# Running LayerNorm sum folded into the depthwise-convolution stage, with an earlier mean and variance and small engine and ordering moves

A Trainium2 kernel in Tile, reviewed for correctness before it was run.

## The reference

~~~python
import jax, jax.numpy as jnp
from jax import lax
import numpy as np
D_MODEL = 1024
BATCH = 1
SEQ = 1024
DEPTH = 1
CHUNK = 64
D_SHORT = D_MODEL
D_CONF = D_MODEL
SHORT_K = 3
CONF_K = 31
D_FF = -(-8 * D_MODEL // (3 * 256)) * 256
N_MOD = 6
EPS = 1e-6
LN_EPS = 1e-5
SPLITS = (D_SHORT, 2 * D_SHORT, 3 * D_SHORT,
          3 * D_SHORT + D_CONF, 3 * D_SHORT + 2 * D_CONF,
          3 * D_SHORT + 2 * D_CONF + D_MODEL)
D_IN = 3 * D_SHORT + 2 * D_CONF + 2 * D_MODEL
kernel_name = 'hybrid_shortconv_conformer_gated_block'
def rms_norm(x, g):
    xf = x.astype(jnp.float32)
    y = xf * lax.rsqrt(jnp.mean(xf * xf, axis=-1, keepdims=True) + EPS)
    return (y * g.astype(jnp.float32)).astype(x.dtype)
def layer_norm(x, g, b):
    xf = x.astype(jnp.float32)
    mu = jnp.mean(xf, axis=-1, keepdims=True)
    var = jnp.mean(jnp.square(xf - mu), axis=-1, keepdims=True)
    y = (xf - mu) * lax.rsqrt(var + LN_EPS)
    return (y * g.astype(jnp.float32) + b.astype(jnp.float32)).astype(x.dtype)
def causal_dwconv(u, w):
    k, ch = w.shape
    return lax.conv_general_dilated(
        u, w.astype(u.dtype)[:, None, :], window_strides=(1,), padding=[(k - 1, 0)],
        dimension_numbers=('NWC', 'WIO', 'NWC'), feature_group_count=ch)
def setup_inputs(seed: int = 0) -> dict:
    key = jax.random.key(seed)
    ks = jax.random.split(key, 20)
    n = jax.random.normal
    d = D_MODEL
    return {
        'x': n(ks[0], (BATCH, SEQ, d), jnp.float32),
        'c': n(ks[1], (BATCH, d), jnp.float32),
        'w_ada': n(ks[2], (DEPTH, d, N_MOD * d), jnp.float32) * (0.5 * d ** -0.5),
        'b_ada': n(ks[3], (DEPTH, N_MOD * d), jnp.float32) * 0.02,
        'norm_mix_g': 1.0 + 0.05 * n(ks[4], (DEPTH, d), jnp.float32),
        'w_in': n(ks[5], (DEPTH, d, D_IN), jnp.float32) * d ** -0.5,
        'conv_short_w': n(ks[6], (DEPTH, SHORT_K, D_SHORT), jnp.float32) * SHORT_K ** -0.5,
        'w_short_out': n(ks[7], (DEPTH, D_SHORT, d), jnp.float32) * D_SHORT ** -0.5,
        'conv_conf_w': n(ks[8], (DEPTH, CONF_K, D_CONF), jnp.float32) * CONF_K ** -0.5,
        'conv_conf_b': n(ks[9], (DEPTH, D_CONF), jnp.float32) * 0.02,
        'conf_ln_g': 1.0 + 0.05 * n(ks[10], (DEPTH, D_CONF), jnp.float32),
        'conf_ln_b': n(ks[11], (DEPTH, D_CONF), jnp.float32) * 0.02,
        'w_conf_out': n(ks[12], (DEPTH, D_CONF, d), jnp.float32) * D_CONF ** -0.5,
        'w_o': n(ks[13], (DEPTH, d, d), jnp.float32) * d ** -0.5,
        'norm_ffn_g': 1.0 + 0.05 * n(ks[14], (DEPTH, d), jnp.float32),
        'w_ffn_in': n(ks[15], (DEPTH, d, 2 * D_FF), jnp.float32) * d ** -0.5,
        'w_ffn_out': n(ks[16], (DEPTH, D_FF, d), jnp.float32) * D_FF ** -0.5,
        'final_norm_g': 1.0 + 0.05 * n(ks[17], (d,), jnp.float32),
    }
def reference(x, c, w_ada, b_ada, norm_mix_g, w_in, conv_short_w, w_short_out,
              conv_conf_w, conv_conf_b, conf_ln_g, conf_ln_b, w_conf_out, w_o,
              norm_ffn_g, w_ffn_in, w_ffn_out, final_norm_g):
    for l in range(DEPTH):
        mod = jax.nn.silu(c) @ w_ada[l] + b_ada[l]
        sh1, sc1, g1, sh2, sc2, g2 = jnp.split(mod[:, None, :], N_MOD, axis=-1)
        h = rms_norm(x, norm_mix_g[l]) * (1.0 + sc1) + sh1
        proj = jnp.einsum('bsd,de->bse', h, w_in[l])
        b_s, c_s, v_s, v_c, gl_c, gate_br = jnp.split(proj, SPLITS[:-1], axis=-1)
        y_a = b_s * causal_dwconv(c_s * v_s, conv_short_w[l])
        y_a = jnp.einsum('bsc,cd->bsd', y_a, w_short_out[l])
        u = v_c * jax.nn.sigmoid(gl_c)
        u = causal_dwconv(u, conv_conf_w[l]) + conv_conf_b[l]
        u = jax.nn.silu(layer_norm(u, conf_ln_g[l], conf_ln_b[l]))
        y_b = jnp.einsum('bsc,cd->bsd', u, w_conf_out[l])
        g_a, g_b = jnp.split(jax.nn.sigmoid(gate_br), 2, axis=-1)
        mix = jnp.einsum('bsd,de->bse', g_a * y_a + g_b * y_b, w_o[l])
        x = x + g1 * mix
        h2 = rms_norm(x, norm_ffn_g[l]) * (1.0 + sc2) + sh2
        a, bgate = jnp.split(jnp.einsum('bsd,df->bsf', h2, w_ffn_in[l]), 2, axis=-1)
        x = x + g2 * jnp.einsum('bsf,fd->bsd', jax.nn.silu(a) * bgate, w_ffn_out[l])
    return rms_norm(x, final_norm_g)
_drawn_inputs = setup_inputs
def setup_inputs(seed=0):
    import zlib
    import numpy as np
    out = dict(_drawn_inputs(seed))
    spreads = {}
    factors = {'norm_mix_g': 3.012,
     'conv_conf_b': 25.169,
     'conf_ln_g': 46.514,
     'conf_ln_b': 64.0,
     'norm_ffn_g': 4.231}
    for name, (base, spread) in spreads.items():
        noise = np.random.default_rng([zlib.crc32(name.encode()), seed]).standard_normal(out[name].shape)
        drawn = base * np.exp(spread * noise) if base else spread * noise
        out[name] = __import__('jax').numpy.asarray(drawn.astype(out[name].dtype))
    for name, factor in factors.items():
        out[name] = (out[name] * factor).astype(out[name].dtype)
    return out
~~~

## The kernel before

This version passed the check below.

~~~python
from contextlib import ExitStack
import numpy as np
import concourse.bass as bass
import concourse.tile as tile
from concourse import mybir
from concourse._compat import with_exitstack
F32 = mybir.dt.float32
F32R = mybir.dt.float32r
AF = mybir.ActivationFunctionType
ALU = mybir.AluOpType
P = 128
D = 1024
T = 1024
H = 512
KC = D // P
DFF = 2816
FC = DFF // P
SK = 3
CK = 31
EPS = 1e-6
LN_EPS = 1e-5
V_GMIX, V_GFFN, V_GFIN, V_LNG, V_LNB, V_CB = (8 * i for i in range(6))
V_SW = 48
V_CW = V_SW + SK * KC
V_ADA = V_CW + CK * KC
NV = V_ADA + 48
ADA_ORDER = [b for k in range(KC) for b in (8 + k, k)] + list(range(16, 48))
LEAD = 7
X1_AT = 2
AHEAD = 2
PAIRS = [
    ("p", 0), ("g", ("b", 2), ("b", 3)), ("p", 1), ("u", 3), ("q", 0), ("g", ("b", 4), ("b", 5)), ("p", 2), ("u", 4),
    ("p", 3), ("g", ("b", 6), ("b", 7)), ("q", 2), ("u", 5), ("p", 4), ("g", ("a", 0), ("a", 1)), ("p", 5), ("u", 6),
    ("q", 4), ("p", 6), ("p", 7), ("u", 7), ("q", 6), ("g", ("a", 2), ("a", 3)),
    ("g", ("a", 4), ("a", 5)), ("g", ("a", 6), ("a", 7)),
]
CONV_READS = 66
NORM_AT = 2
LAG = 2
POOL_LAST = (0, 3, 5)
PRODUCTS = "1265734"
GROUP, GROUPS = 3, 3
REST = 2 * GROUP * GROUPS
PIECES = [(0, 512), (512, 256), (768, 256)]
FILL = 264
@with_exitstack
def block_kernel(ctx: ExitStack, tc: tile.TileContext, xT, c, vecs, ada, w_first, w_plain, w_duals,
                 w_short, w_conf, w_o, w_fi, w_fo, w_last, outT):
    nc = tc.nc
    def pool(name, bufs, **kw):
        return ctx.enter_context(tc.tile_pool(name=name, bufs=bufs, **kw))
    def open_pool(name, bufs, stack=None, **kw):
        p = tc.tile_pool(name=name, bufs=bufs, reuse_waits="tile", **kw)
        return p, (stack.enter_context(p) if stack else p.__enter__())
    def close(*pools):
        for p, _ in reversed(pools):
            p.__exit__(None, None, None)
    cp = pool("const", 1)
    fill = pool("fill", 1)
    tp = pool("t", 58)
    rawp = pool("raw", 3)
    whp = pool("wh", 3)
    wlp = pool("wl", 3)
    psp = pool("ps", 6, space=bass.MemoryType.PSUM)
    ps2p = pool("ps2", 2, space=bass.MemoryType.PSUM)
    dram = pool("scratch", 1, space=bass.MemoryType.DRAM)
    gsp = pool("gs", 6)
    phase_1 = [open_pool("uc", 8), open_pool("diff", 1)]
    ucp, diffp = (p for _, p in phase_1)
    rawbp = pool("raw_b", 2, side="right")
    def ps_tile(name):
        return psp.tile([P, H], F32, tag="ps", name=name)
    def ps2_tile(name):
        return ps2p.tile([P, H], F32, tag="ps2", name=name)
    def hl_tile(name, dt=F32R):
        return tp.tile([P, H], dt, tag="t", name=name)
    def s_tile(name, dt=F32):
        return hl_tile(name, dt)
    def g_tile(name):
        return gsp.tile([P, H], F32, tag="gs", name=name)
    def f32(t):
        return t.bitcast(F32)
    halves = (slice(0, H), slice(H, T))
    nc.gpsimd.memset(fill.tile([P, FILL], F32, name="fill"), 0.0)
    vec = cp.tile([P, NV], F32, name="vec")
    cs = cp.tile([P, D], F32, name="cs")
    ones = cp.tile([P, P], F32, name="ones")
    nc.vector.memset(ones, 1.0)
    eps1 = cp.tile([P, 1], F32, name="eps1")
    nc.vector.memset(eps1, EPS)
    eps2 = cp.tile([P, 1], F32, name="eps2")
    nc.vector.memset(eps2, LN_EPS)
    mod = cp.tile([P, 48], F32, name="mod")
    aff1 = cp.tile([P, KC], F32, name="aff1")
    aff2 = cp.tile([P, KC], F32, name="aff2")
    wsum = cp.tile([P, CK // 2 * KC], F32, name="wsum")
    def col(base, k):
        return vec[:, base + k : base + k + 1]
    def modc(i):
        return mod[:, i : i + 1]
    raws = [rawp] * 3 + [rawbp] * 2
    def raw_tile(n=1024):
        raws.append(raws.pop(0))
        return raws[-1].tile([P, 1024], F32, tag="raw", name="raw")[:, :n]
    def load(src, n=1024):
        raw = raw_tile(n)
        nc.sync.dma_start(raw, src)
        return raw
    def weights(src, n=1024, after=(), lo_engine=nc.vector):
        return split_w(load(src, n), n, after, lo_engine)
    def split_w(raw, n, after=(), lo_engine=nc.vector):
        wh = whp.tile([P, 1024], F32R, tag="wh", name="wh")[:, :n]
        wl = wlp.tile([P, 1024], F32R, tag="wl", name="wl")[:, :n]
        with ExitStack() as order:
            for ins in after:
                order.enter_context(tc.issue_after(ins))
            nc.scalar.copy(wh, raw)
            lo_engine.tensor_tensor(wl, raw, f32(wh), ALU.subtract)
        return wh, wl
    def dual_units(mats, n, early=False, eng=nc.vector):
        a = {}
        def get(*blocks):
            for b in blocks:
                a[b] = load(mats[("11", "12", "21", "22").index(b)], n)
        def unit(m):
            if early:
                get(*{"1": ("11",), "2": ("12",), "6": ("21", "22", "11"), "3": ("12",), "4": ("22",)}.get(m, ()))
            elif m == "1":
                get("11", "12", "21", "22")
            if m in "12":
                return split_w(a["1" + m], n, (), eng)
            if m == "6":
                a["s1"] = a["22"] if early else raw_tile(n)
                eng.tensor_tensor(a["s1"], a["21"], a["22"], ALU.add)
                eng.tensor_tensor(a["21"], a["21"], a["11"], ALU.add)
                eng.tensor_tensor(a["11"], a["11"], a["s1"], ALU.add)
            elif m == "3":
                eng.tensor_tensor(a["12"], a["12"], a["11"], ALU.add)
            return split_w(a[{"6": "11", "5": "s1", "7": "21", "3": "12", "4": "22"}[m]], n, (), eng)
        return {m: (lambda m=m: unit(m)) for m in PRODUCTS}
    plan = [(w_first[k], LEAD * P) for k in range(KC)]
    plan += [(w_plain[0], 1024)]
    for d in range(len(PAIRS) // 2):
        units = dual_units([w_duals[d, m] for m in range(4)], 1024, eng=nc.gpsimd)
        plan += [units[m] for m in PRODUCTS]
    plan += [(w_short[k], 1024, (), nc.gpsimd) for k in range(KC)]
    plan += [(w[k], 1024) for w in (w_conf, w_o) for _ in range(2) for k in range(KC)]
    ready = []
    def next_w(ahead=AHEAD):
        fetch(ahead + 1)
        return ready.pop(0)
    def fetch(n):
        while plan and len(ready) < n:
            unit = plan.pop(0)
            ready.append(unit() if callable(unit) else weights(*unit))
    def modulation(i, raw=None):
        b = ADA_ORDER[i]
        if raw is None:
            raw = load(ada[i])
        else:
            nc.sync.dma_start(raw, ada[i])
        nc.vector.tensor_tensor_reduce(
            out=raw, in0=raw, in1=cs, scale=1.0, scalar=col(V_ADA, b),
            op0=ALU.mult, op1=ALU.add, accum_out=modc(b),
        )
    def affine(dst, k, sc, g):
        nc.vector.scalar_tensor_tensor(
            out=dst[:, k : k + 1], in0=modc(sc + k), scalar=1.0, in1=col(g, k),
            op0=ALU.add, op1=ALU.mult,
        )
    def mm3(outs, wsl, w, xs, first, last, again=False):
        wh, wl = w[0][:, wsl], w[1][:, wsl]
        for ps, (xh, xl) in zip(outs, xs):
            nc.tensor.matmul(ps, wh, xh, start=first, stop=False, skip_group_check=again)
            nc.tensor.matmul(ps, wh, xl, start=False, stop=False, skip_group_check=again)
        for ps, (xh, _) in zip(outs, xs):
            mm3.ins = nc.tensor.matmul(ps, wl, xh, start=False, stop=last, skip_group_check=again).ins
    def col_block(w, act, hs, name):
        outs = [ps_tile(f"{name}{h}") for h in hs]
        for k in range(KC):
            mm3(outs, slice(k * P, k * P + P), w, [act[k][h] for h in hs], k == 0, k == KC - 1)
        return outs
    def product(banks, m, t, evac=None, between=None, y_tile=ps2_tile):
        w = next_w()
        b = {"1": "x", "6": "x", "7": "x", "4": "x", "2": "y", "5": "z", "3": "z"}[m]
        n = len(t)
        for p in range(2):
            if m in "125":
                banks[b, p] = (y_tile if b == "y" else ps_tile)(b)
            ps = banks[b, p]
            for k in range(n):
                c0 = (p * n + k) * P
                mm3([ps], slice(c0, c0 + P), w, [t[k]], m in "125" and k == 0, k == n - 1, m in "6734")
            if evac:
                evac(p, m, ps)
            if between and p == 0:
                between()
    def split(src, tile_of, name):
        hi, lo = tile_of(name + "h", dt=F32R), tile_of(name + "l", dt=F32R)
        nc.scalar.copy(hi, src)
        split.ins = nc.vector.tensor_tensor(lo, src, f32(hi), ALU.subtract).ins
        return hi, lo
    def t_pair(name):
        return hl_tile(name + "h"), hl_tile(name + "l")
    def t_split(src, hi, lo):
        nc.scalar.copy(hi, src)
        nc.vector.tensor_tensor(lo, src, f32(hi), ALU.subtract)
    def minus(out, a, b):
        nc.vector.scalar_tensor_tensor(out=out, in0=a, scalar=-1.0, in1=b, op0=ALU.mult, op1=ALU.subtract)
    def rstd_start(ss, eps, name, n=H, tile_of=g_tile):
        r, t = tile_of(name + "r")[:, :n], tile_of(name + "t")[:, :n]
        ss = ss[:, :n]
        nc.scalar.activation(t, ss, AF.Ln, bias=eps)
        exp = nc.scalar.activation(r, t, AF.Exp, scale=-0.5)
        return ss, eps, r, t, exp.ins
    def rstd_end(ss, eps, r, t, exp):
        nc.vector.scalar_tensor_tensor(out=t, in0=r, scalar=-0.5, in1=r, op0=ALU.mult, op1=ALU.mult)
        nc.vector.scalar_tensor_tensor(out=t, in0=ss, scalar=eps, in1=t, op0=ALU.add, op1=ALU.mult)
        nc.vector.scalar_tensor_tensor(out=r, in0=t, scalar=1.5, in1=r, op0=ALU.add, op1=ALU.mult)
        return r
    def rstd(*args):
        return rstd_end(*rstd_start(*args))
    def load_ln(ins):
        with tc.issue_after(ins):
            nc.scalar.activation(cp.tile([P, 1], F32, name="ln"), ones[:, :1], AF.Ln)
    def modulate(src, r, scale, shift, name):
        begin = nc.vector.scalar_tensor_tensor(out=src, in0=src, scalar=scale, in1=r, op0=ALU.mult, op1=ALU.mult)
        hi, lo = hl_tile(name + "h"), hl_tile(name + "l")
        act = nc.scalar.activation(hi, src, AF.Identity, bias=shift)
        last = nc.vector.scalar_tensor_tensor(
            out=lo, in0=src, scalar=shift, in1=f32(hi), op0=ALU.add, op1=ALU.subtract
        )
        nc.scalar.activation(src, src, AF.Identity, bias=shift)
        modulate.ins = begin.ins, act.ins, last.ins
        return hi, lo
    def first_operands(act, n=2):
        return [(next_w(), act(k)) for k in range(n)]
    def row_blocks(act, n, name, ops=(), unit=lambda k: next_w()):
        outs = [(ps_tile if o < 6 else ps2_tile)(f"{name}{o}") for o in range(n)]
        ops = list(ops)
        for k in range(KC):
            if k == len(ops):
                xs = act(k)
                ops.append((unit(k), xs))
            if k == KC - 2:
                continue
            for o in range(n):
                for kk in range(KC - 2, KC) if k == KC - 1 else (k,):
                    w, xs = ops[kk]
                    mm3([outs[o]], slice(o * P, o * P + P), w, [xs], kk == 0, kk == KC - 1)
        return outs
    x = {}
    def squares_x(h):
        for k in range(KC):
            x[k, h] = s_tile(f"x{k}{h}")
            nc.sync.dma_start(x[k, h], xT[k, :, halves[h]])
            sq = g_tile("sq")
            nc.scalar.activation(sq, x[k, h], AF.Square, scale=1.0 / 32.0)
            if k == 0:
                acc = sq
            else:
                eng = nc.gpsimd if h else nc.vector
                eng.tensor_tensor(acc, acc, sq, ALU.add)
        return acc
    def norm_start(acc, name, n=H, tile_of=g_tile, ss_tile=ps_tile):
        ss = ss_tile("ss")
        nc.tensor.matmul(ss[:, :n], ones, acc, start=True, stop=True)
        return rstd_start(ss, eps1, name, n, tile_of)
    u = []
    gate_dram = {(b, j): dram.tile([P, T], F32, name=f"gate_{b}{j}") for b in "ab" for j in range(KC)}
    def uc_tile(name, n=T + CK - 1, dt=F32):
        return ucp.tile([P, T + CK - 1], dt, tag="uc", name=name)[:, :n]
    def u_tile(j):
        t = uc_tile(f"u{j}")
        nc.gpsimd.memset(t[:, : CK - 1], 0.0)
        return t
    def glu(j, h, gl, vc):
        if h == 0:
            u.append(u_tile(j))
        sig = g_tile("sig")
        nc.scalar.activation(sig, gl, AF.Sigmoid)
        nc.vector.tensor_tensor(u[j][:, CK - 1 + h * H : CK - 1 + (h + 1) * H], vc, sig, ALU.mult)
    def gate(b, j, h, ps):
        sig = g_tile("sig")
        nc.scalar.activation(sig, ps, AF.Sigmoid)
        nc.scalar.dma_start(gate_dram[b, j][:, halves[h]], sig)
    hT = [[None, None] for _ in range(KC)]
    rx_0 = rstd_end(*norm_start(squares_x(0), "rx0"))
    nc.sync.dma_start(cs, c.to_broadcast([P, D]))
    nc.sync.dma_start(vec, vecs)
    silu = nc.scalar.activation(cs, cs, AF.Silu)
    load_ln(silu.ins)
    def lead_w(k):
        return weights(w_first[k], LEAD * P, modulate.ins[:1], nc.gpsimd if k > X1_AT + 2 else nc.vector)
    def act_x(k, h):
        nonlocal rx_1
        if h == 0:
            with ExitStack() as after:
                if k:
                    after.enter_context(tc.issue_after(modulate.ins[0]))
                for i in range(2 * k, 2 * k + 2):
                    modulation(i, ucp.tile([P, T + CK - 1], F32, tag="uc", name="ada")[:, :D])
            affine(aff1, k, 8, V_GMIX)
        hT[k][h] = modulate(x[k, h], rx_1 if h else rx_0, aff1[:, k : k + 1], modc(k), f"h{k}{h}")
        if h == 0:
            if k == X1_AT:
                rx_1 = squares_x(1)
            elif k == X1_AT + 2:
                with tc.issue_after(mm3.ins), tc.issue_after(modulate.ins[1]):
                    rx_1 = norm_start(rx_1, "rx1", ss_tile=ps2_tile)
            elif k == X1_AT + 3:
                with tc.issue_after(modulate.ins[2]):
                    rx_1 = rstd_end(*rx_1)
        return hT[k][h]
    rx_1 = None
    for h in range(2):
        lead = row_blocks(lambda k: act_x(k, h), LEAD, "lead", **({} if h else {"unit": lead_w}))
        for j in range(LEAD // 2):
            glu(j, h, lead[2 * j], lead[2 * j + 1])
        gate("b", 0, h, lead[-1])
    KH = KC // 2
    th = {m: [None] * KH for m in PRODUCTS}
    t2 = []
    for k in range(KH):
        (b11, b12), (b21, b22) = ((x[i, 0], x[i, 1]) for i in (k, k + KH))
        th["1"][k], th["2"][k], th["3"][k] = hT[k][0], hT[k + KH][0], hT[k + KH][1]
        nc.vector.tensor_tensor(b11, b11, b12, ALU.subtract)
        t2 = hl_tile("t2", dt=F32)
        minus(t2, b11, b22)
        th["6"][k] = t_pair("t2")
        t_split(t2, *th["6"][k])
        minus(b21, t2, b21)
        nc.vector.tensor_tensor(b12, b22, b12, ALU.subtract)
    for h, ps in enumerate(col_block(next_w(), hT, (0, 1), "gb")):
        gate("b", 1, h, ps)
    for m, i, h in (("5", 0, 0), ("7", 0, 1), ("4", KH, 0)):
        for k in range(KH):
            th[m][k] = t_pair("t")
            t_split(x[k + i, h], *th[m][k])
    sc = [None] * KC
    q_dram = {}
    def q_store(j):
        for h in range(2):
            s = uc_tile("qs", T, F32R)
            nc.scalar.copy(s[:, :H], sc[j][:, halves[h]])
            nc.gpsimd.tensor_tensor(s[:, H:], sc[j][:, halves[h]], f32(s[:, :H]), ALU.subtract)
            q_dram[j, h] = dram.tile([P, T], F32, name=f"q{j}{h}")
            nc.sync.dma_start(q_dram[j, h], f32(s))
    def short_conv(j, p):
        sc[j] = uc_tile(f"sc{j}", T)
        nc.scalar.activation(sc[j], p[:, :T], AF.Copy, scale=col(V_SW, j))
        for s in range(1, SK):
            nc.vector.scalar_tensor_tensor(
                out=sc[j], in0=p[:, s : s + T], scalar=col(V_SW + s * KC, j), in1=sc[j], op0=ALU.mult, op1=ALU.add
            )
    reads = []
    def plus(out, ps, b):
        reads.append(nc.vector.tensor_tensor(out, ps, b, ALU.add).ins)
    def minus_times(out, a, b):
        nc.vector.scalar_tensor_tensor(out=out, in0=a, scalar=-1.0, in1=b, op0=ALU.mult, op1=ALU.mult)
    def win_evac(pairs):
        st = [{} for _ in pairs]
        def start(e, kind, j):
            if kind == "u":
                u.append(u_tile(j))
                e["b"] = [u[j][:, CK - 1 + h * H : CK - 1 + (h + 1) * H] for h in range(2)]
            elif kind == "p":
                e["p"] = uc_tile(f"p{j}", T + SK - 1)
                nc.gpsimd.memset(e["p"][:, : SK - 1], 0.0)
                e["b"] = [e["p"][:, SK - 1 + h * H : SK - 1 + (h + 1) * H] for h in range(2)]
            elif kind == "g":
                e["t"] = [uc_tile("sig", T) for _ in range(2)]
                e["b"], e["c"] = ([t[:, s] for s in halves] for t in e["t"])
        def evac(i, m, ps):
            kind, j, *rest = pairs[i]
            e = st[i]
            if m == "1":
                start(e, kind, j)
                if kind == "q":
                    e["b"] = [g_tile("m")]
            if m == "6" and kind == "q":
                e["b"].append(g_tile("v"))
            if m in "16":
                nc.scalar.copy(e["b"][m == "6"], ps)
            elif m in "23":
                h = m == "3"
                b = e["b"][h]
                plus(b, ps, b)
                if kind == "u" and h:
                    nc.vector.tensor_tensor(b, b, e["z"], ALU.mult)
                elif kind == "p" and h:
                    minus_times(b, e["z"], b)
                elif kind == "q":
                    nc.vector.tensor_tensor(sc[j][:, halves[h]], b, sc[j][:, halves[h]], ALU.mult)
                elif kind == "g":
                    nc.scalar.activation(b, b, AF.Sigmoid)
            elif m == "5":
                e["z"] = e["c"][1] if kind == "g" else g_tile("z")
                nc.scalar.copy(e["z"], ps)
            elif m == "7":
                plus(e["z"], ps, e["z"])
                if kind in "ug":
                    nc.scalar.activation(e["z"], e["z"], AF.Sigmoid, scale=-1.0)
                elif kind == "q":
                    minus_times(sc[j + 1][:, halves[1]], e["z"], sc[j + 1][:, halves[1]])
            else:
                if kind in "ug":
                    sig = e["c"][0] if kind == "g" else g_tile("sig")
                    nc.scalar.activation(sig, ps, AF.Sigmoid, scale=-1.0)
                if kind == "u":
                    nc.vector.tensor_tensor(e["b"][0], e["b"][0], sig, ALU.mult)
                elif kind == "p":
                    minus_times(e["b"][0], ps, e["b"][0])
                    short_conv(j, e["p"])
                elif kind == "q":
                    minus_times(sc[j + 1][:, halves[0]], ps, sc[j + 1][:, halves[0]])
                    for i in range(2):
                        q_store(j + i)
                else:
                    for g, t in zip((j, *rest), e["t"]):
                        nc.scalar.dma_start(gate_dram[g], t)
        return evac
    qT = [[None, None] for _ in range(KC)]
    def q_load(j, h):
        qT[j][h] = t_pair(f"q{j}{h}")
        for t, s in zip(qT[j][h], halves):
            nc.sync.dma_start(f32(t), q_dram[j, h][:, s])
    taps = vec[:, V_CW : V_CW + CK // 2 * 2 * KC].rearrange("p (j two k) -> p j two k", two=2, k=KC)
    nc.vector.tensor_tensor(wsum.rearrange("p (j k) -> p j k", k=KC), taps[:, :, 0], taps[:, :, 1], ALU.add)
    cv_dram = [dram.tile([P, T], F32, name=f"cv{j}") for j in range(KC)]
    NE = (T + CK - 1) // 2
    TAPS = CK // 2 * 3 + 2
    def conv(j):
        eo = u[j].rearrange("p (n two) -> p n two", two=2)
        ev, od = eo[:, :, 0], eo[:, :, 1]
        diff = diffp.tile([P, T + CK - 1], F32, tag="diff", name="diff")
        d, e = diff[:, :NE], diff[:, NE : 2 * NE - 1]
        with tc.issue_after(reads[j * CONV_READS // KC]):
            nc.vector.tensor_tensor(d, ev, od, ALU.subtract)
            nc.vector.tensor_tensor(e, ev[:, 1:], od[:, : NE - 1], ALU.subtract)
        a0, a1 = ps2_tile("c0"), ps2_tile("c1")
        n = 0
        def tap(out, src, s, wt, acc):
            nonlocal n
            n += 1
            with tc.issue_after(reads[(j * TAPS + n) * CONV_READS // (KC * TAPS)]):
                nc.vector.scalar_tensor_tensor(
                    out=out, in0=src[:, s : s + H], scalar=wt, in1=acc, op0=ALU.mult, op1=ALU.add
                )
        nc.scalar.activation(a0, od[:, :H], AF.Copy, scale=wsum[:, j : j + 1])
        for s in range(1, CK // 2 + 1):
            last = s == CK // 2
            tap(a0, od, s, col(V_CW + 2 * s * KC, j) if last else wsum[:, s * KC + j : s * KC + j + 1], a0)
        for s in range(CK // 2):
            tap(a1, e, s, col(V_CW + (2 * s + 1) * KC, j), a1 if s else a0)
        for s in range(CK // 2 + 1):
            tap(a0, d, s, col(V_CW + 2 * s * KC, j), a0)
        for i, a in enumerate((a0, a1)):
            nc.scalar.activation(eo[:, : H, i], a, AF.Identity, bias=col(V_CB, j))
        nc.scalar.dma_start(cv_dram[j], u[j][:, :T])
    cv = []
    def ln_mean():
        tot = diffp.tile([P, T + CK - 1], F32, tag="diff", name="tot")[:, :T]
        for j in range(KC):
            cv.append(uc_tile(f"cv{j}", T))
            nc.sync.dma_start(cv[j], cv_dram[j])
            if j:
                nc.vector.tensor_tensor(tot, tot if j > 1 else cv[0], cv[j], ALU.add)
        nc.vector.tensor_scalar(tot, tot, 1.0 / D, None, ALU.mult)
        for h in range(2):
            mps = ps_tile("mu")
            nc.tensor.matmul(mps, ones, tot[:, halves[h]], start=True, stop=True)
            nc.scalar.copy(tot[:, halves[h]], mps)
        return tot
    def ln_squares():
        sqs = [None, None]
        for j in range(KC):
            nc.vector.tensor_tensor(cv[j], cv[j], mu, ALU.subtract)
            for h in range(2):
                sq = g_tile("sq")
                nc.scalar.activation(sq, cv[j][:, halves[h]], AF.Square, scale=1.0 / 32.0)
                if j == 0:
                    sqs[h] = sq
                else:
                    nc.vector.tensor_tensor(sqs[h], sqs[h], sq, ALU.add)
        return sqs
    def ln_rstd(sqs):
        rl = []
        for h in range(2):
            vps = ps_tile("var")
            nc.tensor.matmul(vps, ones, sqs[h], start=True, stop=True)
            rl.append(rstd(vps, eps2, f"rl{h}"))
        return rl
    n_duals = len(PAIRS) // 2
    for d in range(n_duals):
        banks, evac = {}, win_evac(PAIRS[2 * d : 2 * d + 2])
        for i, m in enumerate(PRODUCTS):
            product(banks, m, th[m], evac, y_tile=ps_tile)
            if d == n_duals - 1:
                for n in range(4 * i, min(4 * i + 4, 2 * KC)):
                    q_load(n // 2, n % 2)
    for j in range(KC):
        conv(j)
    ma = {}
    for j in range(KC):
        for h, ps in enumerate(col_block(next_w(), qT, (0, 1), "ya")):
            ga = g_tile("ga")
            nc.gpsimd.dma_start(ga, gate_dram["a", j][:, halves[h]])
            ma[j, h] = s_tile(f"ma{j}{h}")
            nc.vector.tensor_tensor(ma[j, h], ps, ga, ALU.mult)
        if j == 1:
            mu = ln_mean()
            sqs = ln_squares()
        if j == 6:
            rl = ln_rstd(sqs)
        modulation(16 + j)
    def act_b(k, h):
        z = cv[k][:, halves[h]]
        nc.vector.tensor_tensor(z, z, rl[h], ALU.mult)
        nc.scalar.activation(z, z, AF.Silu, bias=col(V_LNB, k), scale=col(V_LNG, k))
        modulation(24 + KC * h + k)
        return split(z, s_tile, "zs")
    mg = [[None, None] for _ in range(KC)]
    def join(o, h, g):
        nc.vector.tensor_tensor(g, g, ma[o, h], ALU.add)
        mg[o][h] = split(g, hl_tile, f"mg{o}{h}")
    ops = ()
    for h in range(2):
        yb = row_blocks(lambda k: act_b(k, h), KC, "yb", ops)
        if h == 0:
            ops = first_operands(lambda k: act_b(k, 1))
        gs = []
        for o in range(KC):
            g = g_tile("gb")
            nc.gpsimd.dma_start(g, gate_dram["b", o][:, halves[h]])
            nc.vector.tensor_tensor(g, yb[o], g, ALU.mult)
            gs.append(g)
            if o >= 4:
                join(o - 4, h, gs[o - 4])
        for o in range(KC - 4, KC):
            join(o, h, gs[o])
    x1 = [None] * KC
    x1_dram = [dram.tile([P, T], F32, name=f"x1_dram{j}") for j in range(KC)]
    def mix(j, h):
        xr = g_tile("xr")
        nc.gpsimd.dma_start(xr, xT[j, :, halves[h]])
        (o,) = col_block(next_w(), mg, (h,), "mix")
        if h == 0:
            x1[j] = ucp.tile([P, T + CK - 1], F32, tag="uc", name=f"x1{j}")[:, :T]
        dst = x1[j][:, halves[h]]
        nc.vector.scalar_tensor_tensor(out=dst, in0=o, scalar=modc(16 + j), in1=xr, op0=ALU.mult, op1=ALU.add)
        nc.gpsimd.dma_start(x1_dram[j][:, halves[h]], dst)
        sq = nc.scalar.activation(xr, dst, AF.Square, scale=1.0 / 32.0)
        if j == KC - 1:
            load_ln(sq.ins)
        if j == 0:
            sums[h] = xr
        else:
            nc.vector.tensor_tensor(sums[h], sums[h], xr, ALU.add)
    def h2_of(k, h, r2, hi_lo=None):
        t = x1[k][:, halves[h]]
        nc.vector.scalar_tensor_tensor(out=t, in0=t, scalar=aff2[:, k : k + 1], in1=r2, op0=ALU.mult, op1=ALU.mult)
        if hi_lo:
            hi, lo = hi_lo
            nc.scalar.activation(hi, t, AF.Identity, bias=modc(24 + k))
            nc.vector.scalar_tensor_tensor(
                out=lo, in0=t, scalar=modc(24 + k), in1=f32(hi), op0=ALU.add, op1=ALU.subtract
            )
        nc.scalar.activation(t, t, AF.Identity, bias=modc(24 + k))
        return t
    ts = {m: [None] * (KC // 2) for m in PRODUCTS}
    def norm_2_first():
        r2 = rstd_end(*norm_start(sums[0], "r2"))
        for k in range(KC):
            ts["12"[k // KH]][k % KH] = hl = t_pair(f"h2{k}")
            h2_of(k, 0, r2, hl)
    def norm_2_last(r2):
        r2 = rstd_end(*r2)
        t2 = []
        for k in range(KH):
            h2_of(k, 1, r2)
            b22 = h2_of(k + KH, 1, r2)
            b11, b12 = (x1[k][:, s] for s in halves)
            nc.vector.tensor_tensor(b11, b11, b12, ALU.subtract)
            t2.append(hl_tile("t2", dt=F32))
            minus(t2[k], b11, b22)
            ts["6"][k] = t_pair("t2")
            t_split(t2[k], *ts["6"][k])
        for k in range(KH):
            ts["5"][k] = t_pair("t1")
            t_split(x1[k][:, halves[0]], *ts["5"][k])
        for k in range(KH):
            b12, b22 = x1[k][:, halves[1]], x1[k + KH][:, halves[1]]
            nc.vector.tensor_tensor(b12, b22, b12, ALU.subtract)
            ts["7"][k] = t_pair("t3")
            t_split(b12, *ts["7"][k])
        for k in range(KH):
            ts["3"][k] = t_pair("b22")
            t_split(x1[k + KH][:, halves[1]], *ts["3"][k])
        b21 = [x1[k + KH][:, halves[0]] for k in range(KH)]
        for k in range(KH):
            minus(b21[k], t2[k], b21[k])
        for k in range(KH):
            ts["4"][k] = t_pair("t4")
            t_split(b21[k], *ts["4"][k])
    sums = {}
    for h in range(2):
        for j in range(KC):
            mix(j, h)
            if h == 1 and j == 0:
                for k in range(KC):
                    affine(aff2, k, 32, V_GFFN)
                norm_2_first()
    N_IN = FC // 2
    in_units = [dual_units([w_fi[d, m] for m in range(4)], 1024, d < 2) for d in range(N_IN)]
    in_order = [(d, m) for d in range(2) for m in "12"] + [(d, m) for d in range(2) for m in PRODUCTS[2:]]
    in_order += [(d, m) for d in range(2, N_IN) for m in PRODUCTS]
    plan += [in_units[d][m] for d, m in in_order]
    ha = {}
    in_banks = [{} for _ in range(N_IN)]
    def in_tile(d, m):
        if m == "1" or (m == "6" if d == 0 else m == "5" and d > 1):
            return g_tile("g" + m)
        return hl_tile("g" + m, dt=F32) if d == 0 else gip.tile([P, H], F32, tag="g", name="g" + m)
    def in_evac(d):
        def evac(p, m, ps):
            f = 2 * d + p
            if m in "165":
                ha[f, m] = t = in_tile(d, m)
                nc.scalar.copy(t, ps)
            elif m == "2":
                nc.vector.tensor_tensor(ha[f, "1"], ps, ha[f, "1"], ALU.add)
            elif m == "7":
                t = ha[f, "5"]
                nc.vector.tensor_tensor(t, ps, t, ALU.add)
                nc.scalar.activation(t, t, AF.Silu, scale=-1.0)
            elif m == "3":
                t = ha[f, "6"]
                nc.vector.tensor_tensor(t, ps, t, ALU.add)
                nc.vector.tensor_tensor(t, t, ha[f, "5"], ALU.mult)
            else:
                t = gip.tile([P, H], F32, tag="g", name="g4")
                nc.scalar.activation(t, ps, AF.Silu, scale=-1.0)
                nc.vector.tensor_tensor(t, t, ha[f, "1"], ALU.mult)
                ha[f, "4"] = t
        return evac
    hid_dram = {}
    def store(key, src):
        s = stagep.tile([P, T], F32R, tag="stage", name="stage")
        t_split(src, s[:, :H], s[:, H:])
        hid_dram[key] = dram.tile([P, T], F32R, name="hid" + "_".join(map(str, key)))
        nc.gpsimd.dma_start(hid_dram[key], s)
    def hid_set(d):
        (b11, b12), (b21, b22) = ((ha[2 * d + p, "4"], ha[2 * d + p, "6"]) for p in range(2))
        if 2 * d >= REST:
            for p, half in enumerate(((b11, b12), (b21, b22))):
                for h in range(2):
                    store((2 * d + p, h), half[h])
            return
        store((d, "1"), b11)
        store((d, "2"), b21)
        t2 = gip.tile([P, H], F32, tag="g", name="t2")
        nc.vector.tensor_tensor(b11, b11, b12, ALU.subtract)
        minus(t2, b11, b22)
        store((d, "6"), t2)
        store((d, "5"), b11)
        nc.vector.tensor_tensor(b12, b22, b12, ALU.subtract)
        store((d, "7"), b12)
        store((d, "3"), b22)
        minus(b21, t2, b21)
        store((d, "4"), b21)
    def t_load(key):
        hl = t_pair("t")
        for t, s in zip(hl, halves):
            nc.gpsimd.dma_start(t, hid_dram[key][:, s])
        return hl
    to = {}
    def group_load(g, m):
        to[g, m] = [t_load((g * GROUP + i, m)) for i in range(GROUP)]
    def in_product(d, m):
        product(in_banks[d], m, ts[m], in_evac(d), y_tile=ps_tile if d == 1 else ps2_tile)
        if d == N_IN - 1:
            group_load(0, m)
    def norm_2_start():
        nonlocal r2
        r2 = norm_start(sums[1], "r2")
    r2 = None
    product(in_banks[0], "1", ts["1"], in_evac(0), norm_2_start)
    for d, m in in_order[1:4]:
        in_product(d, m)
    norm_2_last(r2)
    close(*phase_1)
    raws.append(open_pool("raw_a", 1, side="right", stack=ctx)[1])
    x1ap = open_pool("x1a", 2, side="right", stack=ctx)[1]
    phase_2 = [open_pool("gi", 7), open_pool("stage", 3, side="right")]
    gip, stagep = (p for _, p in phase_2)
    for d, m in in_order[4:]:
        in_product(d, m)
        if m == PRODUCTS[-1]:
            if 2 <= d < 6:
                for i in range(40 + 2 * (d - 2), 42 + 2 * (d - 2)):
                    modulation(i, x1ap.tile([P, T], F32, tag="x1", name="ada"))
            hid_set(d)
    ng2 = cp.tile([P, KC], F32, name="ng2")
    nc.vector.tensor_scalar(ng2, mod[:, 40:48], -1.0, None, ALU.mult)
    x1 = [x1ap.tile([P, T], F32, tag="x1", name=f"x1{j}") for j in range(2)]
    for j in range(2):
        nc.gpsimd.dma_start(x1[j], x1_dram[j])
    close(*phase_2)
    x1bp = open_pool("x1b", 6, stack=ctx)[1]
    x1 += [x1bp.tile([P, T], F32, tag="x1", name=f"x1{j}") for j in range(2, KC)]
    for j in (4, 5, 2, 3, 6, 7):
        nc.gpsimd.dma_start(x1[j], x1_dram[j])
    def out_evac(d):
        def evac(p, m, ps):
            low = m in "574"
            j = 2 * d + p + 4 * low
            dst = x1[j][:, halves[m in "6537"]]
            nc.vector.scalar_tensor_tensor(
                out=dst, in0=ps, scalar=ng2[:, j : j + 1] if low else modc(40 + j), in1=dst, op0=ALU.mult, op1=ALU.add
            )
        return evac
    hid = {}
    n = 2 * GROUP * P
    for g in range(GROUPS):
        for d in range(2):
            units = dual_units([w_fo[g, d, m] for m in range(4)], n)
            plan += [units[m] for m in PRODUCTS]
    for g in range(GROUPS):
        for d in range(2):
            banks = {}
            for m in PRODUCTS:
                product(banks, m, to[g, m], out_evac(d))
                if d == 0 and m == "1":
                    if g < GROUPS - 1:
                        for q in PRODUCTS:
                            group_load(g + 1, q)
                    else:
                        for h in range(2):
                            for f in range(REST, FC):
                                hid[f, h] = t_load((f, h))
    ws = {}
    for f in range(REST, FC, 2):
        for oh in range(2):
            raw = load(w_last[(f - REST) // 2, oh])
            for d in range(2):
                ws[f + d, oh] = t_pair("lw")
                t_split(raw[:, d * H : (d + 1) * H], *ws[f + d, oh])
    LAST = len(PIECES) - 1
    def wide_tile(name):
        return hl_tile(name, dt=F32)
    def on_pool(i, j):
        return i < LAST or j in POOL_LAST
    def piece_out(i, j):
        at, n = PIECES[i]
        h, off = at // H, at % H
        o = ps_tile("y")[:, :n]
        for f in range(REST, FC):
            xs = tuple(t[:, off : off + n] for t in hid[f, h])
            c0 = (j % 4) * P
            mm3([o], slice(c0, c0 + P), ws[f, j // 4], [xs], f == REST, f == FC - 1)
        dst = x1[j][:, at : at + n]
        evac = nc.vector.scalar_tensor_tensor(out=dst, in0=o, scalar=modc(40 + j), in1=dst, op0=ALU.mult, op1=ALU.add)
        piece_out.ins = evac.ins
        sq = wide_tile("sq")[:, :n]
        act = nc.scalar.activation(sq, dst, AF.Square, scale=1.0 / 32.0)
        if i == LAST and j == KC - 1:
            load_ln(act.ins)
        if on_pool(i, j):
            nc.scalar.activation(dst, dst, AF.Copy, scale=col(V_GFIN, j))
        sqs.append(sq)
    def piece_sum(i, j):
        with tc.issue_after(piece_out.ins):
            nc.vector.tensor_tensor(sqs[0], sqs[0], sqs[j], ALU.add)
    def piece_scale(i, rf):
        at, n = PIECES[i]
        m = H // n
        for j in range(0, KC, m):
            ys = wide_tile("y") if m > 1 else x1[j][:, at : at + n]
            ys = ys.rearrange("p (m n) -> p m n", n=n)
            for d in range(m):
                y, src = ys[:, d], x1[j + d][:, at : at + n]
                if on_pool(i, j + d):
                    nc.gpsimd.tensor_tensor(y, src, rf, ALU.mult)
                else:
                    nc.vector.scalar_tensor_tensor(
                        out=y, in0=src, scalar=col(V_GFIN, j + d), in1=rf, op0=ALU.mult, op1=ALU.mult
                    )
            nc.sync.dma_start(outT[j : j + m, :, at : at + n].rearrange("m p n -> p m n"), ys)
    def piece_norm(i, acc):
        return norm_start(acc, "rf", PIECES[i][1], wide_tile)
    for i in range(len(PIECES)):
        acc, sqs = sqs[0] if i else None, []
        lag = LAG if i == LAST else 0
        for j in range(KC):
            piece_out(i, j)
            if j > lag:
                piece_sum(i, j - lag)
            if i and j == NORM_AT:
                norm = piece_norm(i - 1, acc)
            if i and j == NORM_AT + 3:
                with tc.issue_after(piece_out.ins):
                    rf = rstd_end(*norm)
                piece_scale(i - 1, rf)
        for j in range(KC - lag, KC):
            piece_sum(i, j)
    piece_scale(LAST, rstd_end(*piece_norm(LAST, sqs[0])))
def _chunks(v):
    return v.reshape(-1, P).T
def _cols(w, blocks):
    w = w.reshape(KC, P, -1, P).transpose(2, 1, 0, 3)
    return np.ascontiguousarray(w[blocks]).reshape(len(blocks), P, KC * P)
def _duals(w, rows, ks):
    w = w.reshape(w.shape[0] // P, P, -1, P)
    n = len(rows[0]) // 2
    return np.stack([
        w[list(k)][:, :, list(r)].reshape(len(k), P, n, 2, P).transpose(2, 1, 3, 0, 4).reshape(n, P, -1)
        for r in rows for k in ks
    ], axis=1)
def kernel(**inputs):
    import concourse.bacc as bacc
    from concourse.bass_utils import run_bass_kernel_spmd
    i = {k: np.asarray(v) for k, v in inputs.items()}
    x = i["x"].reshape(T, D)
    vecs = np.concatenate(
        [_chunks(i[n].reshape(-1)) for n in ("norm_mix_g", "norm_ffn_g", "final_norm_g", "conf_ln_g", "conf_ln_b",
                                             "conv_conf_b", "conv_short_w", "conv_conf_w", "b_ada")],
        axis=1,
    )
    w_in = i["w_in"][0]
    j = list(range(KC))
    bs, cc, vs, vc, gl, ga, gb = ([8 * n + m for m in j] for n in range(7))
    n = LEAD // 2
    lead = [b for m in j[:n] for b in (gl[m], vc[m])] + gb[:1]
    at = {"u": lambda m: (vc[m], gl[m]), "p": lambda m: (cc[m], vs[m]), "q": lambda m: (bs[m], bs[m + 1]),
          "g": lambda *gs: [(ga if b == "a" else gb)[m] for b, m in gs]}
    pairs = [at[kind](*a) for kind, *a in PAIRS]
    w_fi, w_fo = i["w_ffn_in"][0], i["w_ffn_out"][0]
    arrays = {
        "xT": x.T.reshape(KC, P, T),
        "c": i["c"],
        "vecs": vecs,
        "ada": i["w_ada"][0].reshape(D, 48, P).transpose(1, 2, 0)[ADA_ORDER],
        "w_first": w_in.reshape(KC, P, -1, P)[:, :, lead].reshape(KC, P, LEAD * P),
        "w_plain": _cols(w_in, gb[1:2]),
        "w_duals": _duals(w_in, list(zip(*pairs)), [range(KC // 2), range(KC // 2, KC)]),
        "w_short": _cols(i["w_short_out"][0], j),
        "w_conf": i["w_conf_out"][0].reshape(KC, P, D),
        "w_o": _cols(i["w_o"][0], j),
        "w_fi": _duals(w_fi, [[FC + f for f in range(FC)], list(range(FC))], [range(KC // 2), range(KC // 2, KC)]),
        "w_fo": np.stack([_duals(w_fo, [range(4), range(4, 8)], [range(f, f + 2 * GROUP, 2), range(f + 1, f + 2 * GROUP, 2)])
                          for f in range(0, REST, 2 * GROUP)]),
        "w_last": w_fo[REST * P :].reshape(-1, 2, P, 2, H).transpose(0, 3, 2, 1, 4).reshape(-1, 2, P, 1024),
    }
    nc = bacc.Bacc("TRN2", target_bir_lowering=False, num_devices=1, dynamic_dma_scratch_size=4096)
    feeds, args = {}, []
    for name, a in arrays.items():
        feeds[f"in_{name}"] = np.ascontiguousarray(a)
        args.append(nc.dram_tensor(f"in_{name}", a.shape, F32, kind="ExternalInput").ap())
    args.append(nc.dram_tensor("outT", (KC, P, T), F32, kind="ExternalOutput").ap())
    with tile.TileContext(nc) as tc:
        block_kernel(tc, *args)
    r = run_bass_kernel_spmd(nc, [feeds], core_ids=[0])
    out = r.results[0]["outT"]
    return np.ascontiguousarray(out.reshape(D, T).T).reshape(1, T, D)
~~~

## The change

The change takes the LayerNorm mean off the critical path. Each `conv(j)` adds its finished channel block, while still in SBUF, to two half-width running sums `tot[h]`. The ones-matmul can then run right after the first `ya` block, with `1/D` folded into the PSUM evacuation. The reload of `cv` moves into `ln_squares`, `ln_rstd` comes one block earlier, the `p` padding memset goes to VectorE, and `act_b` issues its split before the modulation work.

~~~diff
--- before.py
+++ after.py
@@ -365,9 +365,9 @@
                 u.append(u_tile(j))
                 e["b"] = [u[j][:, CK - 1 + h * H : CK - 1 + (h + 1) * H] for h in range(2)]
             elif kind == "p":
                 e["p"] = uc_tile(f"p{j}", T + SK - 1)
-                nc.gpsimd.memset(e["p"][:, : SK - 1], 0.0)
+                nc.vector.memset(e["p"][:, : SK - 1], 0.0)
                 e["b"] = [e["p"][:, SK - 1 + h * H : SK - 1 + (h + 1) * H] for h in range(2)]
             elif kind == "g":
                 e["t"] = [uc_tile("sig", T) for _ in range(2)]
                 e["b"], e["c"] = ([t[:, s] for s in halves] for t in e["t"])
@@ -457,27 +457,30 @@
             tap(a0, d, s, col(V_CW + 2 * s * KC, j), a0)
         for i, a in enumerate((a0, a1)):
             nc.scalar.activation(eo[:, : H, i], a, AF.Identity, bias=col(V_CB, j))
         nc.scalar.dma_start(cv_dram[j], u[j][:, :T])
+        for h in range(2):
+            if j == 1:
+                nc.vector.tensor_tensor(tot[h], u[0][:, halves[h]], u[1][:, halves[h]], ALU.add)
+            elif j > 1:
+                nc.vector.tensor_tensor(tot[h], tot[h], u[j][:, halves[h]], ALU.add)
     cv = []
+    tot = [hl_tile(f"tot{h}", dt=F32) for h in range(2)]
     def ln_mean():
-        tot = diffp.tile([P, T + CK - 1], F32, tag="diff", name="tot")[:, :T]
+        mu = []
+        for h in range(2):
+            mps = ps_tile("mu")
+            nc.tensor.matmul(mps, ones, tot[h], start=True, stop=True)
+            nc.scalar.activation(tot[h], mps, AF.Copy, scale=1.0 / D)
+            mu.append(tot[h])
+        return mu
+    def ln_squares():
+        sqs = [None, None]
         for j in range(KC):
             cv.append(uc_tile(f"cv{j}", T))
             nc.sync.dma_start(cv[j], cv_dram[j])
-            if j:
-                nc.vector.tensor_tensor(tot, tot if j > 1 else cv[0], cv[j], ALU.add)
-        nc.vector.tensor_scalar(tot, tot, 1.0 / D, None, ALU.mult)
-        for h in range(2):
-            mps = ps_tile("mu")
-            nc.tensor.matmul(mps, ones, tot[:, halves[h]], start=True, stop=True)
-            nc.scalar.copy(tot[:, halves[h]], mps)
-        return tot
-    def ln_squares():
-        sqs = [None, None]
-        for j in range(KC):
-            nc.vector.tensor_tensor(cv[j], cv[j], mu, ALU.subtract)
             for h in range(2):
+                nc.vector.tensor_tensor(cv[j][:, halves[h]], cv[j][:, halves[h]], mu[h], ALU.subtract)
                 sq = g_tile("sq")
                 nc.scalar.activation(sq, cv[j][:, halves[h]], AF.Square, scale=1.0 / 32.0)
                 if j == 0:
                     sqs[h] = sq
@@ -507,20 +510,21 @@
             ga = g_tile("ga")
             nc.gpsimd.dma_start(ga, gate_dram["a", j][:, halves[h]])
             ma[j, h] = s_tile(f"ma{j}{h}")
             nc.vector.tensor_tensor(ma[j, h], ps, ga, ALU.mult)
-        if j == 1:
+        if j == 0:
             mu = ln_mean()
             sqs = ln_squares()
-        if j == 6:
+        if j == 5:
             rl = ln_rstd(sqs)
         modulation(16 + j)
     def act_b(k, h):
         z = cv[k][:, halves[h]]
         nc.vector.tensor_tensor(z, z, rl[h], ALU.mult)
         nc.scalar.activation(z, z, AF.Silu, bias=col(V_LNB, k), scale=col(V_LNG, k))
+        hl = split(z, s_tile, "zs")
         modulation(24 + KC * h + k)
-        return split(z, s_tile, "zs")
+        return hl
     mg = [[None, None] for _ in range(KC)]
     def join(o, h, g):
         nc.vector.tensor_tensor(g, g, ma[o, h], ALU.add)
         mg[o][h] = split(g, hl_tile, f"mg{o}{h}")
~~~

## The check

The check is the build for the chip, then a run in the instruction-level simulator with its race detector on. The run must end, and the outputs must be finite and agree with the reference within bounds. The ways it can end:

A. it passes
B. a data race: two accesses to the same memory (SBUF, PSUM or DRAM) that nothing orders, a PSUM bank conflict among them
C. a semaphore race: a wait that different increments can meet, or an increment or clear that is not ordered with a wait and can change what the wait sees
D. deadlock or hang: instructions wait on each other for ever, whether the build finds the cycle, the simulator stops, or the run times out
E. NaN or inf turns up in an output or on the way
F. wrong values: finite, but they differ from the reference by more than the check allows
G. a read of memory that was never written or still holds another tile's data, or an access out of bounds
H. the build refuses the kernel: no space, an operand or instruction that the hardware rules do not allow, or a check of the builder such as low-precision accumulation
I. the chip stops the program with an error

## The review, before the run

**Values and layout.** `conv` writes its result through `eo[:, : H, i]`, so `u[j][:, :T]` holds the block in time order, and `u[j][:, halves[h]]` is the right half. For j = 1 the sum starts from `u[0] + u[1]`; later blocks add on. Ones-matmul followed by `scale=1.0 / D` equals the old scaling before the matmul. `ln_squares` subtracts `mu[h]` per half. These are safe.

**Engines and operands.** `nc.vector.memset` on the `p` padding is legal and Tile orders it before the taps. Each new `tensor_tensor` has both SBUF inputs starting at partition 0. The matmul into `mu` is one 512-column fp32 bank.

**DRAM and races.** `cv_dram[j]` is stored before `cv[j]` loads it, and Tile tracks both. The adds only read `u[j]`, as the store does. In `act_b`, the modulation touches its own raw tile and `mod` columns.

**Lifetime of `u[j]`: the doubtful place.** Before the change, a `u[j]` slot was freed once its store to `cv_dram[j]` ended. Now `u[0]` must also survive until `nc.vector.tensor_tensor(tot[h], u[0]..., u[1]..., ALU.add)`, and every later `u[j]` until its own add in the same chain. The `uc` tag has 8 slots, shared by `u`, `p`, `sc`, `sig` and `qs`. The twelve duals need `u` slots back while they run.

**When can `tot` be written?** `tot[h]` comes from `hl_tile`, hence tag `"t"` with 58 slots. The tile() call stands before the dual loop, but the slot is taken at the first write, inside `conv(1)`. The convs are traced after the whole dual loop. Earlier in code order in the same tag stand the 32 `qT` tiles, first written by `q_load` in the last dual. First writes of one tag keep code order, so `tot` waits for all 32.

During the duals, `th` holds 7 × 4 × 2 = 56 tiles, leaving 2 free. Those two are enough for `tot` by count, but `qT[0][0]` stands in front of it. The other 30 `qT` tiles need slots freed by products of d = 11. No `u` can therefore be released before d = 11.

**Counting `uc` with every `u` held.**
- After d = 2: u0 to u3, 4 slots. In d = 2 itself the count reaches 8, and `qs` can wait for the two `sig` tiles.
- After d = 3 (p2, u4): u0 to u4 and sc2, 6 slots.
- d = 4 is `("p", 3)` with a gate pair. p3 makes 7, and the first `sig` makes 8. The second `sig`, first written by product 5's `nc.scalar.copy(e["z"], ps)`, needs a ninth.

Nothing can free one. p3 is released only after `short_conv` writes sc3, which is also `uc` and comes later. sc2 waits for `("q", 2)` in d = 5. The first `sig` leaves only at the gate's store, which needs product 3, whose accumulation into product 5's bank needs product 5's `nc.scalar.copy(e["z"], ps)` into the missing tile. The `u` tiles wait for `tot`, which waits for `qT` and d = 11. The cycle is closed.

The old code kept conv-stage tiles out of tags that the duals write: `diff` has its own pool, and `c0`/`c1` use `ps2` while the duals pass `y_tile=ps_tile`. `tot` is the first conv-stage tile to share a tag with tiles first written in the dual loop.

**Remaining doubt.** If `tot` could overtake `qT`, its two tiles would fit in the two free slots near the end of d = 2, u0 and u1 would be freed, and the `uc` count at d = 4 would peak at 8. The change would then pass.

**Later slots.** `qT` 32 + `ma` 16 + `tot` 2 = 50 of 58. The `gs` and `ps` use of the earlier mean and variance is no heavier than before.

The least trusted line is `tot = [hl_tile(f"tot{h}", dt=F32) for h in range(2)]` together with its first write in `conv(1)`.

A 0.19, B 0.02, C 0.01, D 0.71, E 0.01, F 0.02, G 0.02, H 0.02, I 0.00

Forecast: D

## The result

The version deadlocked.

~~~text
DeadlockException: Deadlock detected!
Tile q01h_3826 (needed by I-3828, InstDMACopy from kernel.py::427) is waiting for a slot of tag 't' of pool 't' (bufs=58); all of that tag's slots are held by h00h_191, h00l_192, h10h_231, h10l_232, h20h_271, h20l_272, h30h_350, h30l_351, h40h_390, h40l_391, h41h_721, h41l_722, h50h_436, h50l_437, h51h_754, h51l_755, h60h_479, h60l_480, h61h_787, h61l_788, h70h_498, h70l_499, h71h_799, h71l_800, q00h_3822, q00l_3823, t2h_873, t2h_882, t2h_891, t2h_900, t2l_874, t2l_883, t2l_892, t2l_901, th_1002, th_1006, th_1010, th_966, th_970, th_974, th_978, th_982, th_986, th_990, th_994, th_998, tl_1003, [cut]
Tile raw_2435 (needed by I-2436, InstDMACopy from kernel.py::107) is waiting for a slot of tag 'raw' (without tag= or offset=, a tile's tag is its name) of pool 'raw_b' (bufs=2); all of that tag's slots are held by raw_2189, raw_2191.
Tile sig_2057 (needed by I-2155, InstTensorCopy from kernel.py::399) is waiting for a slot of tag 'uc' of pool 'uc' (bufs=8); all of that tag's slots are held by p3_2040, sc2_2000, sig_2056, u0_551, u1_556, u2_561, u3_1306, u4_1812.
Tile wh_2302 (needed by I-2304, InstTensorCopy from kernel.py::117) is waiting for a slot of tag 'wh' (without tag= or offset=, a tile's tag is its name) of pool 'wh' (bufs=3); all of that tag's slots are held by wh_2123, wh_2156, wh_2267.
Tile raw_2439 (needed by I-2440, InstDMACopy from kernel.py::107) is waiting for a slot of tag 'raw' (without tag= or offset=, a tile's tag is its name) of pool 'raw' (bufs=3); all of that tag's slots are held by raw_2193, raw_2263, raw_2433.
If the tiles on a line above must be live at the same time, raise bufs= for their tag or give some of them another tag.
  line 865, in kernel: with tile.TileContext(nc) as tc:
~~~

## The repair

A later version passed the same check. Against the failing version:

~~~diff
--- before.py
+++ after.py
@@ -459,12 +459,11 @@
             nc.scalar.activation(eo[:, : H, i], a, AF.Identity, bias=col(V_CB, j))
         nc.scalar.dma_start(cv_dram[j], u[j][:, :T])
         for h in range(2):
-            if j == 1:
-                nc.vector.tensor_tensor(tot[h], u[0][:, halves[h]], u[1][:, halves[h]], ALU.add)
-            elif j > 1:
-                nc.vector.tensor_tensor(tot[h], tot[h], u[j][:, halves[h]], ALU.add)
+            nc.vector.tensor_tensor(tot[h], tot[h], u[j][:, halves[h]], ALU.add)
     cv = []
     tot = [hl_tile(f"tot{h}", dt=F32) for h in range(2)]
+    for t in tot:
+        nc.gpsimd.memset(t, 0.0)
     def ln_mean():
         mu = []
         for h in range(2):
~~~

## Why

**The lines.** `tot = [hl_tile(f"tot{h}", dt=F32) for h in range(2)]` puts the running sum in tag `t`. Its first write is in `conv(1)`, `nc.vector.tensor_tensor(tot[h], u[0][:, halves[h]], u[1][:, halves[h]], ALU.add)`. The tile() call stands before the dual loop, but a slot is given at the first write, and the convs come after that loop in the code. The 32 `qT` tiles of the same tag are first written by `q_load` in the last dual, d = 11. So `tot` stands behind all of them.

**Tag `t`.** The seven `th` lists hold 7 × 4 × 2 = 56 of 58 slots through the duals. `q_store(0)` runs in d = 2, so the load of `q00` was ready and took the last two slots: the message lists `q00h_3822` and `q00l_3823` as holders and `q01h_3826` as the waiter. The list is cut, but its 47 printed names contain no `tot`, and eleven more `tl` tiles would complete 58.

**Tag `uc`.** Each `u` now lives until its add into `tot`. The holders match the count for d = 4, `("p", 3)` with a gate pair: u0 to u4, `sc2`, `p3` and the first `sig` make 8. The second `sig` is first written by product 5's `nc.scalar.copy(e["z"], ps)`, which counts out to line 399, as printed for `sig_2057`.

**The cycle, in code order.**
- In d = 4, `sig_2057` needs a `uc` slot. Holders u0 and u1 are last read by an add after the loop.
- That add needs `tot`, which stands behind the `q` tiles of d = 11.
- `q01h` needs a slot of the `th` operands, last read by products of d = 11.
- Those products come after d = 4, where product 7's `plus` reads the missing tile and product 4 reuses the bank that `plus` must read.

The `raw` and `wh` waits have higher numbers than I-2155 and read as the weight queue backing up.

**Not only a shortage.** The last q stores are in d = 10 (`("q", 6)`). Under the order rule `tot` could not be written before then, however many slots `t` had. Raising `bufs` of `t` alone should therefore not help (not run).

**The repair.** `nc.gpsimd.memset(t, 0.0)` moves the first write of `tot` ahead of the dual loop, so `tot` takes the two free slots (56 + 2 = 58). The `q` tiles then wait for slots released in d = 11, which nothing earlier needs. Zero-seeding also lets every block use `tensor_tensor(tot[h], tot[h], u[j]...)`, so u0 is released after `conv(0)` instead of `conv(1)`. This cures the cycle, and the sum keeps its meaning.

The `p` memset on VectorE, the moved `cv` reload, the earlier `ln_mean` and `ln_rstd` and the reordered `act_b` all remain in the passing version and have nothing to do with the fault.

**Not settled.** Whether the memset would pass with the old j == 1 form is not run. By count it should: `conv(1)` is paced to end in d = 2, and d = 4 would then peak at 8. A separate pool for `tot` is not run either, and whether there is space for it is not shown.

## On a chip

Nothing reaches a chip: the exception is raised while the kernel is built, at `with tile.TileContext(nc) as tc:`. The cycle is no false alarm under Tile's rule, since no order that keeps the first writes of a tag in code order satisfies these slots; the Trainium skill's page on debugging hangs names an unsatisfiable set of dependencies as a cause of hangs, but no such program was made here.

## The review in hindsight

The review was right, and the message confirms its detail. The deciding step was to place the first write of `tot` rather than its tile() call: "the slot is taken at the first write, inside `conv(1)`", behind the 32 `qT` tiles of the same tag.

The second step was the `uc` count with every `u` held. It gave u0 to u4, `sc2`, `p3` and one `sig`, with the ninth slot wanted at `nc.scalar.copy(e["z"], ps)`. The tool printed exactly these eight holders and that line.

The review could have said more on one point. It argued mainly from slots that d = 11 must free. The `q` loads for j = 4 to 7 also cannot be ready before d = 8 and d = 10, when their stores run, so the order alone blocks `tot` at any slot count.

## What to carry to other kernels

When a change makes a long-lived tile accumulate from tiles of another pool, find the accumulator's first write in code order and list every tile of its tag first written before it; the place of the tile() call does not say when the slot is taken. Then recount the source pool with each source held until its new last reader, trip by trip. If the accumulator stands behind tiles that only a late trip can write, more slots may not help, while an early first write, such as a zero fill, moves it ahead.
